# A change to a kernel

A Trainium2 kernel in raw Bass. Each change is traced through the code before it is run; then its result is given, and at the end why.

## The inputs

From the reference program:

~~~python
D_MODEL = 1024
BATCH = 1
SEQ = 256
DEPTH = 1
CHUNK = 64
GLA_HEADS = 4
GLA_DK = 64
GLA_DV = 128
GLA_GATE_RANK = 16
GLA_TAU = 16.0
ATT_HEADS = 8
ATT_DH = 64
IDX_HEADS = 8
IDX_DH = 32
TOPK_MAX = 256
Q_BLOCK = CHUNK
REL_BUCKETS = 32
REL_MAX_DIST = 128
N_GROUPS = 4
EXPERTS_PER_GROUP = 8
N_EXPERTS = N_GROUPS * EXPERTS_PER_GROUP
EXPERT_TOPK = 2
D_EXPERT = 128
EPS = 1e-6
GLA_QK_W = GLA_HEADS * GLA_DK
GLA_V_W = GLA_HEADS * GLA_DV
ATT_W = ATT_HEADS * ATT_DH
IDX_Q_W = IDX_HEADS * IDX_DH
SPLITS = (GLA_QK_W, GLA_QK_W, GLA_V_W, GLA_V_W, GLA_GATE_RANK, ATT_W, ATT_W, ATT_W, IDX_Q_W, IDX_DH, IDX_HEADS, D_MODEL, D_MODEL)
D_IN = 2 * GLA_QK_W + 2 * GLA_V_W + GLA_GATE_RANK + 3 * ATT_W + IDX_Q_W + IDX_DH + IDX_HEADS + 2 * D_MODEL
DEPTH_2 = 2
N_A_LAYERS = DEPTH_2 // 2
N_B_LAYERS = DEPTH_2 - N_A_LAYERS
D_FF = 2816
D_RNN = 1344
N_LRU_BLOCKS = 16
LRU_BLOCK = D_RNN // N_LRU_BLOCKS
CONV_WIDTH = 4
LRU_C = 8.0
N_HEADS = 16
HEAD_DIM = 64
Q_BLOCK_2 = 128
def setup_inputs(seed=0):
    out = dict(first_inputs(seed))
    for name, value in second_inputs(seed + 1).items():
        if name != "x":
            out[name + "_2"] = value
    return out
def setup_inputs(seed=0):
    import zlib
    import numpy as np
    out = dict(_drawn_inputs(seed))
    spreads = {}
    factors = {'g_gla': 4.161,
     'g_q': 8.0,
     'g_k': 8.0,
     'b_re': 8.0,
     'rg_b_a_2': 21.656,
     'rg_b_x_2': 8.0,
     'rel_bias': 3.267,
     'b_rg': 6.391,
     'ffn1_post_g_2': 2.727,
     'ffn2_post_g_2': 3.395,
     'kv_norm_g_2': 2.914}
    for name, (base, spread) in spreads.items():
        noise = np.random.default_rng([zlib.crc32(name.encode()), seed]).standard_normal(out[name].shape)
        drawn = base * np.exp(spread * noise) if base else spread * noise
        out[name] = jnp.asarray(drawn.astype(out[name].dtype))
    for name, factor in factors.items():
        out[name] = (out[name] * factor).astype(out[name].dtype)
    return out
~~~

## The kernel

This version passes the check below. Parts that the changes do not touch are left out, as marked.

~~~python
from contextlib import ExitStack
import numpy as np
import concourse.bass as bass
from concourse import mybir
F32 = mybir.dt.float32
F32R = mybir.dt.float32r
I32 = mybir.dt.int32
ALU = mybir.AluOpType
ACT = mybir.ActivationFunctionType
AX_X = mybir.AxisListType.X
P = 128
D = 1024
T = 256
NT = T // P
KT = D // P
CH = 64
EPS = 1e-6
RING = 6
PIECE = 1024
WID = 512
C_QA, C_KA, C_VA, C_RA, C_AL = 0, 256, 512, 1024, 1536
C_QB, C_KB, C_VB, C_QI, C_KI, C_WI, C_GA = 1552, 2064, 2576, 3088, 3344, 3376, 3384
MIXW = C_GA
D_IN = C_GA + 2 * D
E_N = 32
FF = 2816
FT = FF // P
RNN = 1344
NB, BW = 16, 84
RB, RN, RG = 112, 3, 4
BAND = ((0, 168), (0, 336), (112, 336))
BAND_AT = (0, 168, 448)
# ... lines 33 to 47 left out
        lo, hi = CONST[name]
# ... lines 49 to 61 left out
    for at in (0, 32, 64, 96):
# ... lines 63 to 84 left out
class Plan:
# ... lines 86 to 94 left out
    def step(self, i):
        return 2 if i + 1 < len(self.real) and not self.real[i + 1] else 1
def ffn_flags(n):
    return [True, True, False] + [True] * (3 * n - 2)
PLAN = Plan()
# ... lines 100 to 116 left out
RG_CHUNKS = [(RNN * z + c * WID, min(WID, RNN - c * WID)) for z in (1, 0) for c in range(3)]
HID0 = {"moe": 0, "ffn0": E_N, "ffn1": E_N + FT, "ffn2": E_N + 2 * FT, "ffn3": E_N + 3 * FT}
# ... lines 119 to 121 left out
def two_blocks(nc, A, consts, out):
    with ExitStack() as ctx:
# ... lines 124 to 127 left out
        def over(name, cols, dt, home, at, parts=P):
# ... lines 129 to 131 left out
        ps = ctx.enter_context(nc.psum_tensor("ps", [P, 8, 512], F32))
        raw = sb("raw", [RING, PIECE])
        w_hi = sb("w_hi", [RING, PIECE], F32R)
        w_lo = sb("w_lo", [RING, PIECE], F32R)
        x_res = sb("x_res", [NT, D])
        diag = sb("diag", [NT, P])
        rb = sb("rb", [T])
        xT_both = sb("xT_both", [2, KT, T], F32R)
        xT_hi, xT_lo = xT_both[:, 0], xT_both[:, 1]
        hid_hi = sb("hid_hi", [2, T], F32R)
        hid_lo = sb("hid_lo", [2, T], F32R)
        hid_sil = sb("hid_sil", [4, T])
        hid, sil = hid_sil[:, 0:2, :], hid_sil[:, 2:4, :]
# ... lines 145 to 156 left out
        lo_done = sem("lo_done")
        used = sem("used")
# ... lines 159 to 166 left out
        norm_rb = sem("norm_rb")
        norm_tr = sem("norm_tr")
        gate_scaled = sem("gate_scaled")
# ... lines 170 to 172 left out
        norm_hi = sem("norm_hi")
        xT_ready = sem("xT_ready")
        silu_done = sem("silu_done")
        hid_mul = sem("hid_mul")
        hid_scl = sem("hid_scl")
        hid_cmb = sem("hid_cmb")
        hid_hi_ok = sem("hid_hi_ok")
        hid_ready = sem("hid_ready")
# ... lines 181 to 189 left out
        def sig(name):
            if name not in names:
                names[name] = sem(name)
            return names[name]
        def C(name, rows=P):
            lo, hi = CONST[name]
            return con[0:rows, lo:hi]
        ident = C("ident")
        def ar(at, n, parts=P):
            return arena[0:parts, at:at + n]
        small_at = [0]
        def sm(n):
            at = small_at[0]
# ... lines 203 to 209 left out
        S_BR = sm(36)
        S_SSQ = sm(2)
        S_RSTD = sm(2)
        S_SQRT = sm(2)
        S_YSQRT = sm(2)
        S_WARM = sm(1)
# ... lines 216 to 229 left out
        def s_(at, n=1, parts=P):
            return small[0:parts, at:at + n]
# ... lines 232 to 260 left out
        wr_hi = sb("wr_hi", [KT, 36], F32R)
        wr_lo = sb("wr_lo", [KT, 36], F32R)
        strip_dram = nc.dram_tensor("strip_dram", (8, 384), F32, kind="Internal")
        comb_dram = nc.dram_tensor("comb_dram", (E_N, T), F32, kind="Internal")
        comb_b = ar(0, E_N * T).rearrange("p (e t) -> p e t", e=E_N)
        R_ = E_N * T
        lg = ar(R_, 72).rearrange("p (t c) -> p t c", t=NT)
        combT = ar(R_ + 96, 256)
        lgT = ar(R_ + 1700, 256, 36)
# ... lines 270 to 317 left out
        RB_AT = {1: 1, 2: 2, 4: 3, 5: 4, 7: 5, 8: 6}
# ... lines 319 to 325 left out
        def slot_view(buf, s, kn, cw, parts=P):
            return buf[0:parts, s, 0:kn * cw].rearrange("p (k c) -> p k c", k=kn)
# ... lines 328 to 336 left out
        def col_piece(ph, w, f):
            if ph == "moe":
                return w.rearrange("e (p k) c -> e p k c", p=P)[bass.ds(f, 1)].rearrange("e p k c -> (e p) k c")
            return w.rearrange("(p k) (f c) -> p k f c", p=P, c=P)[:, :, bass.ds(f, 1), :].rearrange("p k f c -> p k (f c)")
        def row_piece(ph, w, f):
            if ph == "moe":
                return w[bass.ds(f, 1)].rearrange("e p c -> (e p) c")
            return w.rearrange("(f p) c -> f p c", p=P)[bass.ds(f, 1)].rearrange("f p c -> (f p) c")
        @block.sync
        def _(sp):
            def piece(i, dst, src, w=None, slot_i=None):
                if w is not None:
                    sp.wait_ge(lo_done, w)
                elif i >= RING:
                    sp.wait_ge(lo_done, i - RING + 1)
                s = (i if slot_i is None else slot_i) % RING
                sp.dma_start(dst(s), src).then_inc(raw_in[s], 16)
            sp.dma_start(con[:, 0:P + 1], consts[:, 0:P + 1]).then_inc(sig("ident_in"), 16)
            for t in range(NT):
                sp.dma_start(x_res[:, t, :], x2[:, t, :]).then_inc((x_in, sig("x1_in"))[t], 16)
# ... lines 357 to 365 left out
            def feed_forward(ph, n):
                wg, wu, wd = moe_w if ph == "moe" else ffn_w[ph]
                b = PLAN.start[ph]
                def square(s):
                    return slot_view(raw, s, KT, P)
                def flat(s):
                    return raw[:, s, :]
                def step(f, last=False):
                    piece(b + 3 * f, square, col_piece(ph, wg, f))
# ... lines 375 to 383 stand in the diff
                    for j in range(2):
                        srcs += [col_piece(ph, wg, fs[j + 1]), col_piece(ph, wu, fs[j + 1]), row_piece(ph, wd, fs[j])]
                    for j in range(6):
                        piece(None, flat if j % 3 == 2 else square, srcs[j], w=w[j], slot_i=b + 6 + j)
                piece(b + 3 * n, flat, row_piece(ph, wd, n - 1))
            w_in = A["w_in"][0]
            for i, (k0, kn) in enumerate(A_KS):
# ... lines 391 to 393 left out
            for c0 in IN_COLS:
                for k0 in range(0, KT, 2):
                    piece(i, lambda s: slot_view(raw, s, 2, WID), chunk_src(w_in, c0, WID, k0, 2))
                    i += 1
                    if i == 6:
                        sp.dma_start(con[:, P + 1:CN], consts[:, P + 1:CN]).then_inc(const_in, 16)
# ... lines 400 to 425 left out
            for t in range(NT):
                for h in range(2):
                    r = slice(h * WID, (h + 1) * WID)
                    sp.wait_ge(x_ready, X_FINAL + 2 * t + h + 1)
                    sp.dma_start(out2[:, t, r], x_res[:, t, r]).then_inc(sig("out_done"), 16)
            sp.wait_ge(sig("out_done"), 64)
        @block.gpsimd
        def _(pool):
# ... lines 434 to 441 left out
            pool.wait_ge(used, 3)
# ... lines 443 to 461 left out
            pool.wait_ge(sig("strip_out"), 16)
            for h in range(8):
                pool.dma_start(bias_rev[:, h, :], bass.AP(strip_dram, 384 * h, [[1, P], [1, T]]))\
                    .then_inc(sig("bias_in"), 16)
# ... lines 466 to 474 stand in the diff
                    pool.wait_ge(post_used, j)
                pool.dma_start(g_post[:], posts[j % 3][j // 3:j // 3 + 1, :].broadcast_to([P, D])).then_inc(post_in, 16)
                if j == 3:
                    pool.wait_ge(sig("fc_ok"), 1)
                    pool.dma_start(fk[64:65, :, :], fn).then_inc(sig("fk_rows"), 16)
                    pool.dma_start(fk[65:66, :, :], C("rows", 16)).then_inc(sig("fk_rows"), 16)
                if j == 4:
                    pool.wait_ge(used, PLAN.start["q"])
                    pool.dma_start(fq[64:65, :, :], C("rows", 16)).then_inc(sig("fq_rows"), 16)
                    pool.dma_start(fq[65:66, :, :], fc).then_inc(sig("fq_rows"), 16)
                if j == 0:
# ... lines 486 to 488 left out
                    for name, w in (("rg_w_a_2", rg_wa), ("rg_w_x_2", rg_wx)):
                        v = A[name][0].rearrange("(g b) i o -> b i g o", b=4)
                        for blk in range(4):
                            for i in range(RN):
                                lo_, hi_ = max(blk * BW, i * RB), min((blk + 1) * BW, (i + 1) * RB)
                                if lo_ < hi_:
                                    at = BAND_AT[i] + blk * BW - BAND[i][0]
# ... lines 496 to 501 left out
        def _(pe):
            def mm3(o, a_hi, a_lo, b_hi, b_lo, start, stop):
                pe.matmul(o, a_hi, b_hi, start=start, stop=False)
                pe.matmul(o, a_hi, b_lo, start=False, stop=False)
                return pe.matmul(o, a_lo, b_hi, start=False, stop=stop)
            zeros = con[:, CONST["adm"][0] + P:CONST["adm"][0] + 2 * P]
            def keep_warm(n, bank, add_zeros=False, cols=T):
                for _ in range(n):
                    pe.matmul(ps[:, bank, 0:cols], zeros if add_zeros else ident, con[:, 0:cols], start=not add_zeros,
                              stop=not add_zeros)
            WARM = {1: (2, 2, 8), 2: (0, 0, 0), 3: (2, 2, 0), 4: (2, 3, 2), 5: (2, 3, 2), 7: (2, 3, 2), 8: (2, 3, 2)}
            def norm_group(n, t, g):
                if n == 0:
                    pe.wait_ge((x_in, sig("x1_in"))[t], 16)
                elif g == 0 and (n < 3 or t and n != 6):
                    pe.wait_ge(x_part, X_PART[n] + t * (n < 3))
                else:
                    pe.wait_ge(x_ready, X_AT[n] - 1 + t)
                v = x_res[:, t, :].rearrange("p (c k) -> p k c", k=KT)
                for k in range(4):
                    m = pe.transpose(ps[:, 4 + 2 * t + g, k * P:(k + 1) * P], v[:, 4 * g + k, :], ident)
                m.then_inc(norm_tr, 1)
# ... lines 524 to 528 left out
            def norm(n):
                for t in range(NT):
                    norm_tile(n, t)
                if n in WARM:
                    keep_warm(WARM[n][2], 3)
            def spread(n, bank):
                pe.wait_ge(norm_diag, 2 * RB_AT[n])
                for t in range(NT):
                    m = pe.matmul(ps[:, bank, t * P:(t + 1) * P], C("ones"), diag[:, t, :], start=True, stop=True)
                m.then_inc(sig("rb_ps"), 1)
            def token_major(i, bank, k0, kn, cw, first, last, kslot=None, xT=(xT_hi, xT_lo)):
                s = i % RING
                pe.wait_ge(lo_done, i + 1)
# ... lines 542 to 548 left out
                m.then_inc(used, PLAN.step(i))
# ... lines 550 to 554 left out
            def channel_major(s, o, step, xT=(xT_hi, xT_lo)):
                hi, lo = slot_view(w_hi, s, KT, P), slot_view(w_lo, s, KT, P)
                for k in range(KT):
                    m = mm3(o, hi[:, k, :], lo[:, k, :], xT[0][:, k, :], xT[1][:, k, :], k == 0, k == KT - 1)
                m.then_inc(used, step)
            def channel_major_wide(s, bank, step, both):
# ... lines 561 to 568 left out
                m.then_inc(used, step)
            def first_pair(n, i, outs, steps):
                views = [(slot_view(w_hi, (i + z) % RING, KT, P), slot_view(w_lo, (i + z) % RING, KT, P)) for z in range(2)]
                norm_tile(n, 0)
                keep_warm(WARM[n][1], 7)
                for z in range(2):
                    pe.wait_ge(lo_done, i + z + 1)
                for g in range(2):
                    norm_group(n, 1, g)
                keep_warm(WARM[n][2], 3)
                for g in range(2):
                    pe.wait_ge(norm_hi, 4 * n + 3 + g)
                    for z, (hi, lo) in enumerate(views):
                        for k in range(4 * g, 4 * g + 4):
                            pe.matmul(outs[z], hi[:, k, :], xT_hi[:, k, :], start=k == 0, stop=False)
                            pe.matmul(outs[z], lo[:, k, :], xT_hi[:, k, :], start=False, stop=False)
                pe.wait_ge(xT_ready, 4 * (n + 1))
                for z, (hi, lo) in enumerate(views):
# ... lines 587 to 593 stand in the diff
                    s = (b + 3 * par) % RING
                    pe.wait_ge(lo_done, i + 1)
                    channel_major_wide(s, 4 + par, 1, both)
                    if between:
                        between()
                    pe.wait_ge(lo_done, i + 2)
                    channel_major_wide((s + 1) % RING, 6 + par, 1, both)
                def up_narrow(i, par, step):
                    s = (b + 3 * par) % RING
                    xT = (both[:, 0], both[:, 1])
                    pe.wait_ge(lo_done, i + 1)
                    channel_major(s, ps[:, 4 + par, 0:T], 1, xT)
                    pe.wait_ge(lo_done, i + 2)
                    channel_major((s + 1) % RING, ps[:, 6 + par, 0:T], step, xT)
                def down(hc, i, par, first, last, s=None, tiles=range(NT)):
                    if s is None:
                        s = (b + 3 * (1 - par) + 2) % RING
                    pe.wait_ge(hid_ready, hc)
                    pe.wait_ge(lo_done, i + 1)
                    for t in tiles:
                        c = slice(t * P, (t + 1) * P)
                        for h in range(2):
                            r = slice(h * WID, (h + 1) * WID)
# ... lines 617 to 633 stand in the diff
                f = n - 2
                up(None, f * 3 + b, 0)
                down(f + c0, f * 3 + b + 2, 1, False, False)
                up_narrow(f * 3 + b + 3, 1, 1)
                s = (b + 3 * n) % RING
                down(c0 + n - 1, b + 3 * n - 1, 0, False, False, tiles=(0,))
# ... lines 640 to 657 left out
            def qk_transposes(z, bank):
                for a4 in range(4):
                    for t in range(NT):
                        c0 = (C_QB, C_KB)[z] + a4 * P
# ... lines 662 to 667 left out
            for t in range(NT):
                pe.wait_ge(xT_ready, 2 * t + 2)
                for i, (k0, kn) in enumerate(A_KS):
                    pe.wait_ge(lo_done, i + 1)
# ... lines 672 to 675 left out
                    if t:
                        m.then_inc(used, 1)
# ... lines 678 to 717 left out
            for a2 in range(2):
                for t in range(NT):
                    at = 4 * a2 + 2 * t
# ... lines 721 to 798 left out
            def branch(j):
# ... lines 800 to 802 left out
                bank = ((2, 0), (6, 4))[z][h]
# ... lines 804 to 836 left out
            def out_half(k, t):
                i = PLAN.start["out"] + k
                s = i % RING
                c = slice(t * P, (t + 1) * P)
                pe.wait_ge(lo_done, i + 1)
                for h in range(2):
                    r = slice(h * WID, (h + 1) * WID)
                    m = mm3(ps[:, 2 * t + h, :], xT_hi[:, k, c], xT_lo[:, k, c], w_hi[:, s, r], w_lo[:, s, r],
                            k == 0, k == KT - 1)
                if t:
                    m.then_inc(used, 1)
                elif k == KT - 1:
                    m.then_inc(sig("out0_done"), 1)
# ... lines 850 to 852 left out
            for t in range(NT):
                out_half(0, t)
            mix_transposes(1)
            for k in (1, 2, 3):
                for t in range(NT):
                    out_half(k, t)
# ... lines 859 to 894 stand in the diff
                if g:
                    pe.wait_ge(sig("r_done"), RN * g)
                for j in range(RN):
                    at = RNN + (RN * g + j) * RB
                    for t in range(NT):
# ... lines 900 to 902 left out
            def gate_transposes(g):
# ... lines 904 to 908 left out
                for j in range(RN):
                    at = (RN * g + j) * RB
# ... lines 911 to 914 left out
            def rg_gates(g):
# ... lines 916 to 918 left out
                for z, w, ready in ((0, rg_wa, "r_ps"), (1, rg_wx, "i_ps")):
# ... lines 920 to 923 left out
                    for j in range(RN):
                        terms = ((0, 1), (1, 0, 2), (2, 1))[j]
                        for i in terms:
                            c1 = min(BAND[i][1], (j + 1) * RB)
                            at = BAND_AT[i] + j * RB - BAND[i][0]
# ... lines 929 to 931 left out
            def rg_out(g, tiles=range(RN), tokens=range(NT)):
                pe.wait_ge(sig("rgm_ok"), g + 1)
                for j in tiles:
# ... lines 935 to 937 left out
                    pe.wait_ge(lo_done, i + 1)
# ... lines 939 to 944 left out
                    if 1 in tokens:
                        m.then_inc(used, 1)
# ... lines 947 to 956 left out
            views = [(slot_view(w_hi, (PLAN.start["rgin"] + q) % RING, 2, WID),
                      slot_view(w_lo, (PLAN.start["rgin"] + q) % RING, 2, WID)) for q in range(4)]
            def rounded(t, g):
                pe.wait_ge(norm_hi, 4 * 3 + 2 * t + g + 1)
                for q in (2 * g, 2 * g + 1):
                    pe.wait_ge(lo_done, PLAN.start["rgin"] + q + 1)
                    for k in range(2):
                        for w in views[q]:
                            pe.matmul(ps[:, t, :], xT_hi[:, 2 * q + k, t * P:(t + 1) * P], w[:, k, :],
                                      start=q == 0 and k == 0 and w is views[q][0], stop=False)
# ... lines 967 to 1133 left out
        def _(act):
# ... lines 1135 to 1139 left out
            def hi(i, cols=PIECE, parts=P):
                if i >= len(PLAN.real) or not PLAN.real[i]:
                    return
                act.wait_ge(raw_in[i % RING], 16 * PLAN.real[i])
                if i >= RING:
                    act.wait_ge(used, i - RING + 1)
                act.activation(w_hi[0:parts, i % RING, 0:cols], raw[0:parts, i % RING, 0:cols], ACT.Copy)\
                    .then_inc(hi_done, PLAN.step(i))
            def gained(n, groups=range(4)):
                for j in groups:
# ... lines 1150 to 1154 left out
                    m.then_inc(norm_hi, 1)
# ... lines 1156 to 1161 left out
            def norm(n, ahead=None):
# ... lines 1163 to 1186 left out
            def spread(n, bank):
                act.wait_ge(sig("rb_ps"), RB_AT[n])
                act.activation(rb[:], ps[:, bank, 0:T], ACT.Copy).then_inc(norm_rb, 1)
            def sqrt_table():
                act.activation(s_(S_WARM), C("eps"), ACT.Sqrt)
            def silu(count, par):
                act.wait_ge(gate_scaled, count)
                act.activation(sil[:, par, :], sil[:, par, :], ACT.Silu).then_inc(silu_done, 1)
            def hi_at(s, w_raw, w_used):
                act.wait_ge(raw_in[s], w_raw)
                act.wait_ge(used, w_used)
# ... lines 1198 to 1210 stand in the diff
                        for j in range(3):
                            off = 3 * par + 3 + j
                            s = (b + off) % RING
                            fill = 16 * PLAN.real[b + 6 + off]
                            hi_at(s, h8 + (fill - 16), i0 + (off - RING + 1))
                        silu(act.snap(f + (c0 + par + 1)), par)
                f = n - 2
                for i in (b + 3 * f + 3, b + 3 * f + 4, b + 3 * f + 5):
                    hi(i)
                silu(c0 + f + 1, f % 2)
                f = n - 1
                hi(b + 3 * n)
                silu(c0 + f + 1, f % 2)
                for i in range(b + 3 * n + 1, b + 3 * n + 1 + 3):
                    hi(i)
            def y_squares(j, w, half):
                sqrt_table()
                for t in range(NT):
                    if t == 0:
                        act.wait_ge(y0_done, half)
                    else:
                        act.wait_ge(used, w)
# ... lines 1233 to 1250 left out
            def evict(c, dst, f=ACT.Copy):
                act.wait_ge(used, 3 + 4 * c)
# ... lines 1253 to 1258 left out
            act.wait_ge(used, 3)
# ... lines 1260 to 1332 left out
            act.activation(s_(S_SP, RT, RB), s_(S_SP, RT, RB), ACT.Exp).then_inc(sig("lam_exp"), 1)
# ... lines 1334 to 1342 left out
            def softmax(h, logit, mins, sums, pbuf, sg, at=0):
                for t in range(NT):
                    c = slice(0, P) if t == 0 else slice(P, 3 * P)
                    act.wait_ge(sig(sg), 2 * (at + h) + t + 1)
# ... lines 1347 to 1349 left out
            def pt_copy(h, src_sg, dst, nbuf, sg, pv_sg, bank, at=0):
                act.wait_ge(sig(src_sg), at + h + 1)
                if h >= nbuf:
                    act.wait_ge(sig(pv_sg), at + h - nbuf + 1)
                act.activation(dst[:, h % nbuf, :], ps[:, bank, 0:384], ACT.Copy).then_inc(sig(sg), 1)
# ... lines 1355 to 1376 left out
            mix_split(0)
            his(53, 54)
            mix_split(1)
            his(55, 56, 57, 58)
            hi(PLAN.start["moe"])
# ... lines 1382 to 1403 stand in the diff
            feed_forward("ffn0", FT)
            y_squares(0, PLAN.start["rgin"], 2)
            norm(3, PLAN.start["rgin"] + 3)
            def rg_his(first, last):
                for q in range(first, last + 1):
# ... lines 1409 to 1413 left out
            def rg_evict(c):
                act.wait_ge(used, PLAN.start["rgin"] + sum(len(k_groups(RG_CHUNKS[q][1])) for q in range(c + 1)))
                if c == 0:
                    act.wait_ge(norm_rstd, R_AT[3])
                c0, cw = RG_CHUNKS[c]
# ... lines 1419 to 1430 left out
            def rg_decays(g):
# ... lines 1432 to 1436 left out
                for j in range(RN):
                    sp_ = s_(S_SP + RN * g + j, 1, RB)
                    act.activation(av[:, j, :], gr[:, j, :], ACT.Exp, scale=sp_).then_inc(act_chain, 1)
# ... lines 1440 to 1446 left out
            def rg_hidden(g):
                act.wait_ge(sig("mul_ok"), g + 1)
                if g == 2:
                    act.wait_ge(used, PLAN.start["rgout"])
                act.activation(m_hi[g], hv[g % 2], ACT.Copy).then_inc(sig("rgm_hi"), 1)
# ... lines 1452 to 1557 left out
        def _(dve):
# ... lines 1559 to 1563 left out
            def lo(i, cols=PIECE, parts=P):
                if i >= len(PLAN.real) or not PLAN.real[i]:
                    return
                dve.wait_ge(hi_done, i + 1)
                s = i % RING
                dve.tensor_tensor(w_lo[0:parts, s, 0:cols], raw[0:parts, s, 0:cols], w_hi[0:parts, s, 0:cols].bitcast(F32),
                                  ALU.subtract).then_inc(lo_done, PLAN.step(i))
# ... lines 1571 to 1595 left out
            def norm(n, ahead=(), first=()):
# ... lines 1597 to 1600 left out
                for j in range(4):
                    t, g = j // 2, j % 2
                    dve.wait_ge(norm_hi, 4 * n + j + 1)
# ... lines 1604 to 1608 left out
                    m.then_inc(xT_ready, 1)
# ... lines 1610 to 1614 left out
                if n != 6:
                    for t in range(NT):
                        row_rsqrt(s_(S_RSTD + t), s_(S_SSQ + t), s_(S_SQRT + t), norm_ssq, norm_sqrt, norm_rstd,
                                  R_AT[n] - 1 + t)
                        if n in RB_AT:
                            dve.tensor_scalar(diag[:, t, :], ident, s_(S_RSTD + t), None, ALU.mult).then_inc(norm_diag, 1)
            def scale_gate(w_used, par, bank, both=None):
                if both is None:
                    dve.wait_ge(used, w_used)
                    dve.tensor_tensor(sil[:, par, :], ps[:, bank, 0:T], rb[:], ALU.mult).then_inc(gate_scaled, 1)
                    return
                dve.wait_ge(used, w_used)
                dve.tensor_reduce(sil[:, par, :], ps[:, bank, :].rearrange("p (a t) -> p t a", a=2), AX_X, ALU.add)\
# ... lines 1628 to 1634 stand in the diff
                    beside()
                dve.wait_ge(hid_scl, cnt)
                if e is not None:
                    dve.tensor_tensor(sil[:, par, :], sil[:, par, :], comb_b[:, bass.ds(e, 1), :].rearrange("p e t -> p (e t)"),
                                      ALU.mult).then_inc(hid_cmb, 1)
                    dve.wait_ge(hid_cmb, cmb)
                if both is None:
                    dve.wait_ge(used, w_used)
                    dve.tensor_tensor(hid[:, par, :], sil[:, par, :], ps[:, bank, 0:T], ALU.mult).then_inc(hid_mul, 1)
                else:
                    dve.wait_ge(used, w_used)
                    dve.tensor_reduce(hid[:, par, :], ps[:, bank, :].rearrange("p (a t) -> p t a", a=2), AX_X, ALU.add)\
                        .then_inc(up_sum, 1)
# ... lines 1648 to 1683 stand in the diff
                            off = 3 * par + 3 + j
                            lo_at((b + off) % RING, i0 + (off + 1))
                            if j == 1:
                                scale_gate(i0 + (3 * par + 1), par, 4 + par, dve.snap(f + (w0 + par)))
                        c = dve.snap(f + (c0 + par + 1))
                        e = dve.snap(f + par) if moe else None
# ... lines 1690 to 1693 left out
            def residual(w, first):
                for t in range(NT):
                    if t == 0:
                        dve.wait_ge(first, 1)
                    else:
                        dve.wait_ge(used, w)
# ... lines 1700 to 1705 left out
            def post_norm(j, w, y0, half):
# ... lines 1707 to 1709 left out
                for t in range(NT):
                    if t == 0:
                        dve.wait_ge(y0_done, y0)
                    else:
                        dve.wait_ge(used, w)
# ... lines 1715 to 1840 left out
            dve.tensor_tensor(wr_lo[:], w_r, wr_hi[:].bitcast(F32), ALU.subtract).then_inc(sig("wr_ok"), 1)
# ... lines 1842 to 1904 left out
            def oa_remainder(z):
                dve.wait_ge(sig("oaT_hi"), z + 1)
                r = slice(4 + 2 * z, 6 + 2 * z)
                dve.tensor_tensor(xT_lo[:, r, :].rearrange("p k t -> p (k t)"), ps[:, 5, :],
                                  xT_hi[:, r, :].rearrange("p k t -> p (k t)").bitcast(F32), ALU.subtract).then_inc(sig("oaT_ok"), 1)
# ... lines 1910 to 1923 left out
            for h in range(2):
                r = slice(h * WID, (h + 1) * WID)
                dve.wait_ge(evicted, 8 + h)
                dve.wait_ge(used, B + 2 * (h + 1))
# ... lines 1928 to 1931 left out
            def mix(h):
                r = slice(h * WID, (h + 1) * WID)
                dve.wait_ge(evicted, 10 + h)
                dve.wait_ge(used, B + 4 + 2 * (h + 1))
# ... lines 1936 to 1952 left out
            lo(PLAN.start["moe"])
            lo(PLAN.start["moe"] + 1)
            residual(PLAN.start["moe"], sig("out0_done"))
            norm(1)
            for q in (3, 4):
# ... lines 1958 to 1964 stand in the diff
            el = lg[:, :, 4:36].rearrange("p t (g e) -> p t g e", g=4)
            def v2(i, n, at=0):
                return rt[i][:, 0:16].rearrange("p (t c) -> p t c", t=NT)[:, :, at:at + n]
            def bc(ap, n):
                return ap.unsqueeze(2).broadcast_to([P, NT, n])
            prio4 = C("prio")[:, 0:4].unsqueeze(1).broadcast_to([P, NT, 4])
# ... lines 1971 to 1978 left out
            dve.tensor_tensor(v2(0, 4), gl, bc(gmax, 4), ALU.subtract).then_inc(sig("rt_g"), 1)
# ... lines 1980 to 1989 left out
            link(dve.tensor_reduce(v1, eg, AX_X, ALU.max))
            o1, o2 = v2(9, 8), v2(12, 8)
            first_of(o1, eg, v1, prio8, 8, v2(13, 8), tb)
            link(dve.scalar_tensor_tensor(v2(14, 8), o1, NEG, eg, ALU.mult, ALU.add))
# ... lines 1994 to 1999 stand in the diff
            link(dve.tensor_scalar(w1, d, 1.0, None, ALU.add))
            link(dve.tensor_tensor(w1, w1, rt[2][:, 0:2], ALU.mult))
            link(dve.reciprocal(w1, w1))
            link(dve.tensor_tensor(w2_, w1, d, ALU.mult))
            link(dve.tensor_tensor(o1, o1, bc(w1, 8), ALU.mult))
            link(dve.tensor_tensor(o2, o2, bc(w2_, 8), ALU.mult))
            link(dve.tensor_tensor(o1, o1, o2, ALU.add))
            for t in range(NT):
                m = dve.tensor_tensor(rt[18 + t][:, 0:32].rearrange("p (g e) -> p g e", g=4),
# ... lines 2009 to 2015 stand in the diff
            def softplus():
                y, s1, s2, acc = (s_(S_SP, RT, RB), s_(S_TMP, RT, RB), s_(S_TMP + 32, RT, RB), s_(S_TMP + 64, RT, RB))
                dve.wait_ge(sig("lam_exp"), 1)
                link(dve.tensor_scalar(s2, y, 2.0, None, ALU.add))
# ... lines 2020 to 2238 left out
~~~

## The check

Each version is built for the chip and then run in the instruction-level simulator with its race detector on. The run must end, and the outputs must be finite and agree with the reference within bounds. A version can fail by a data race, a semaphore race, a deadlock, NaN or inf, wrong values, a read of memory that it has not written, or a refusal by the build. The simulator fills memory that was never written with NaN and refuses most reads of bytes that still belong to an earlier tile.

## Change 1, to the kernel above

~~~diff
--- before.py
+++ after.py
@@ -375,9 +375,17 @@
                     piece(b + 3 * f + 1, square, col_piece(ph, wu, f))
                     if f:
                         piece(b + 3 * f + 2, flat, row_piece(ph, wd, f - 1))
-                step(0)
-                step(1)
-                with sp.Fori(1, n // 2) as g:
+                if ph == "moe":
+                    for f in range(4):
+                        at = b + (0, 3, 5, 7)[f]
+                        piece(at, square, col_piece(ph, wg, f))
+                        piece(at + 1, square, col_piece(ph, wu, f))
+                    for f in range(3):
+                        piece(b + 9 + f, flat, row_piece(ph, wd, f))
+                else:
+                    step(0)
+                    step(1)
+                with sp.Fori(2 if ph == "moe" else 1, n // 2) as g:
                     w = [sp.snap(g * 6 + (b + j - RING + 1)) for j in range(6)]
                     fs = [sp.snap(g * 2 - 1), sp.snap(g * 2), sp.snap(g * 2 + 1)]
                     srcs = []
@@ -466,9 +474,10 @@
             pool.wait_ge(sig("combT_ok"), 1)
             pool.dma_start(comb_dram.ap(), combT[0:E_N, :]).then_inc(sig("comb_out"), 16)
             pool.wait_ge(sig("comb_out"), 16)
-            for e0 in range(2, E_N, 10):
-                pool.dma_start(comb_b[:, e0:e0 + 10, :],
-                               bass.AP(comb_dram, e0 * T, [[0, P], [T, 10], [1, T]])).then_inc(sig("comb_in"), 16)
+            for e0, en in ((2, 4), (6, 12), (18, 14)):
+                pool.dma_start(comb_b[:, e0:e0 + en, :],
+                               bass.AP(comb_dram, e0 * T, [[0, P], [T, en], [1, T]]))\
+                    .then_inc(sig("comb2_in" if e0 == 2 else "comb_in"), 16)
             posts = [A["ffn1_post_g_2"], A["mix_post_g_2"], A["ffn2_post_g_2"]]
             for j in range(6):
                 if j:
@@ -587,7 +596,7 @@
                     for k in range(KT):
                         m = pe.matmul(outs[z], hi[:, k, :], xT_lo[:, k, :], start=False, stop=k == KT - 1)
                     m.then_inc(used, steps[z])
-            def feed_forward(ph, n, after_first, between, after_second=None, both=xT_both, norm_n=None):
+            def feed_forward(ph, n, begin, between, after_second=None, both=xT_both, norm_n=None):
                 b = PLAN.start[ph]
                 c0 = HID0[ph]
                 def up(f, i, par, between=None):
@@ -617,17 +626,20 @@
                             m = mm3(ps[:, 2 * t + h, :], hid_hi[:, par, c], hid_lo[:, par, c],
                                     w_hi[:, s, r], w_lo[:, s, r], first, last)
                     m.then_inc(used if 1 in tiles else sig("half_down") if not last else y0_done, 1)
-                if norm_n is None:
-                    up_narrow(b, 0, PLAN.step(b + 1))
+                if ph == "moe":
+                    begin()
+                    for f in range(3):
+                        down(c0 + f + 1, b + 9 + f, f % 2, f == 0, False, s=(b + 9 + f) % RING)
                 else:
-                    first_pair(norm_n, b, (ps[:, 0, 0:T], ps[:, 1, 0:T]), (1, PLAN.step(b + 1)))
-                if after_first:
-                    after_first()
-                up(1, b + 3, 1, between)
-                if after_second:
-                    after_second()
-                down(c0 + 1, b + 5, 0, True, False)
-                with pe.Fori(2, n - 2, 2) as f:
+                    if norm_n is None:
+                        up_narrow(b, 0, PLAN.step(b + 1))
+                    else:
+                        first_pair(norm_n, b, (ps[:, 0, 0:T], ps[:, 1, 0:T]), (1, PLAN.step(b + 1)))
+                    up(1, b + 3, 1, between)
+                    if after_second:
+                        after_second()
+                    down(c0 + 1, b + 5, 0, True, False)
+                with pe.Fori(4 if ph == "moe" else 2, n - 2, 2) as f:
                     for par in range(2):
                         up(None, f * 3 + (b + 3 * par), par)
                         down(f + (c0 + par), f * 3 + (b + 3 * par + 2), 1 - par, False, False)
@@ -859,36 +871,80 @@
             pe.wait_ge(sig("mixT_ok"), 2)
             for t in range(NT):
                 out_half(4, t)
-            for t in range(NT):
-                for k in (5, 6, 7):
-                    out_half(k, t)
-            norm(1)
-            pe.wait_ge(xT_ready, 8)
-            pe.wait_ge(sig("wr_ok"), 1)
-            for k in range(KT):
-                m = mm3(ps[0:36, 1, 0:T], wr_hi[:, k, :], wr_lo[:, k, :], xT_hi[:, k, :], xT_lo[:, k, :],
-                        k == 0, k == KT - 1)
-            m.then_inc(sig("router_ps"), 1)
+            for k in (5, 6, 7):
+                out_half(k, 0)
+            out_half(5, 1)
+            out_half(6, 1)
+            for g in range(2):
+                norm_group(1, 0, g)
+            out_half(7, 1)
+            def routed(k, xT, w, start, stop):
+                return pe.matmul(ps[0:36, 2, 0:T], w[:, k, :], xT[:, k, :], start=start, stop=stop)
+            def moe_begin():
+                b = PLAN.start["moe"]
+                views = [(slot_view(w_hi, (b + z) % RING, KT, P), slot_view(w_lo, (b + z) % RING, KT, P)) for z in range(2)]
+                keep_warm(WARM[1][1], 7)
+                for g in range(2):
+                    norm_group(1, 1, g)
+                keep_warm(WARM[1][2], 3)
+                pe.wait_ge(sig("wr_ok"), 1)
+                for z in range(2):
+                    pe.wait_ge(lo_done, b + z + 1)
+                def rounded(g):
+                    for z, (hi, lo) in enumerate(views):
+                        for k in range(4 * g, 4 * g + 4):
+                            pe.matmul(ps[:, z, 0:T], hi[:, k, :], xT_hi[:, k, :], start=k == 0, stop=False)
+                            pe.matmul(ps[:, z, 0:T], lo[:, k, :], xT_hi[:, k, :], start=False, stop=False)
+                for g in range(2):
+                    pe.wait_ge(norm_hi, 4 + 3 + g)
+                    for k in range(4 * g, 4 * g + 4):
+                        routed(k, xT_hi, wr_hi, k == 0, False)
+                        routed(k, xT_hi, wr_lo, False, False)
+                    if g == 0:
+                        rounded(0)
+                pe.wait_ge(xT_ready, 8)
+                for k in range(KT):
+                    m = routed(k, xT_lo, wr_hi, False, k == KT - 1)
+                m.then_inc(sig("router_ps"), 1)
+                rounded(1)
+                logit_transposes()
+                for z, (hi, lo) in enumerate(views):
+                    for k in range(KT):
+                        m = pe.matmul(ps[:, z, 0:T], hi[:, k, :], xT_lo[:, k, :], start=False, stop=k == KT - 1)
+                    m.then_inc(used, (1, PLAN.step(b + 1))[z])
+                def one_up(i, bank):
+                    pe.wait_ge(lo_done, i + 1)
+                    channel_major(i % RING, ps[:, bank, 0:T], 1)
+                one_up(b + 3, 5)
+                spread(1, 2)
+                one_up(b + 4, 7)
+                one_up(b + 5, 4)
+                combine_transposes()
+                one_up(b + 6, 6)
+                combine_rows()
+                pe.wait_ge(gate_scaled, 2)
+                one_up(b + 7, 5)
+                pe.wait_ge(hid_mul, 2)
+                one_up(b + 8, 7)
+                pe.wait_ge(sig("comb01_ok"), 1)
             def logit_transposes():
                 pe.wait_ge(sig("lgT_ok"), 1)
                 for t in range(NT):
-                    m = pe.transpose(ps[:, 0, 64 * t:64 * t + 36], lgT[:, t * P:(t + 1) * P], ident[0:36, 0:36])
+                    m = pe.transpose(ps[:, 3, 64 * t:64 * t + 36], lgT[:, t * P:(t + 1) * P], ident[0:36, 0:36])
                 m.then_inc(sig("logits_ps"), 1)
             def combine_transposes():
-                keep_warm(5, 1)
+                pe.wait_ge(norm_rb, RB_AT[1])
                 pe.wait_ge(sig("comb_ok"), 1)
                 for t in range(NT):
                     m = pe.transpose(ps[0:E_N, 2, t * P:(t + 1) * P], rt[18 + t][:, 0:E_N], ident)
                 m.then_inc(sig("combT_ps"), 1)
-                pe.wait_ge(norm_rb, RB_AT[1])
+            def combine_rows():
                 pe.wait_ge(sig("combT_ok"), 1)
                 for e in range(2):
                     m = pe.matmul(ps[:, 3, e * T:(e + 1) * T], C("first", E_N)[:, e * P:(e + 1) * P], combT[0:E_N, :],
                                   start=True, stop=True)
                 m.then_inc(sig("comb01_ps"), 1)
-                keep_warm(8, 1)
-                pe.wait_ge(sig("comb01_ok"), 1)
-            feed_forward("moe", E_N, logit_transposes, lambda: spread(1, 3), combine_transposes)
+            feed_forward("moe", E_N, moe_begin, None)
             feed_forward("ffn0", FT, None, lambda: spread(2, 3), norm_n=2)
             def rec_transposes(g):
                 pe.wait_ge(evicted, EV_RG + (1, 2, 2, 3)[g])
@@ -1198,13 +1254,13 @@
                 act.activation(w_hi[:, s, :], raw[:, s, :], ACT.Copy).then_inc(hi_done, 1)
             def feed_forward(ph, n):
                 b, c0 = PLAN.start[ph], HID0[ph]
-                for f in (0, 1):
+                for f in (0, 1) if ph != "moe" else ():
                     for i in (b + 3 * f + 3, b + 3 * f + 4, b + 3 * f + 5)[0 if f else AHEAD[ph]:]:
                         hi(i)
                     if f == 0 and ph in SPREAD:
                         spread(SPREAD[ph], 3)
                     silu(c0 + f + 1, f)
-                with act.Fori(2, n - 2, 2) as f:
+                with act.Fori(4 if ph == "moe" else 2, n - 2, 2) as f:
                     i0 = act.snap(f * 3 + b)
                     h8 = act.snap(f * 8)
                     for par in range(2):
@@ -1382,22 +1438,38 @@
             hi(PLAN.start["moe"] + 1)
             sqrt_table()
             norm(1)
+            M = PLAN.start["moe"]
+            hi(M + 3)
+            hi(M + 4)
             act.wait_ge(sig("router_ps"), 1)
-            act.activation(lgT, ps[0:36, 1, 0:T], ACT.Copy).then_inc(sig("lgT_ok"), 1)
-            for q in (3, 4, 5):
-                hi(PLAN.start["moe"] + q)
+            act.activation(lgT, ps[0:36, 2, 0:T], ACT.Copy).then_inc(sig("lgT_ok"), 1)
+            hi(M + 5)
+            act.activation(s_(S_WARM), C("eps"), ACT.Exp)
             act.wait_ge(sig("rt_g"), 1)
             for t in range(NT):
                 act.activation(rt[1][:, 8 * t:8 * t + 4], rt[0][:, 8 * t:8 * t + 4], ACT.Exp,
                                accum_out=rt[2][:, t:t + 1]).then_inc(sig("rt_e"), 1)
+            hi(M + 6)
             act.wait_ge(sig("rt_d"), 1)
             act.activation(rt[11][:, 0:2], rt[10][:, 0:2], ACT.Exp).then_inc(sig("rt_e"), 1)
-            spread(1, 3)
+            spread(1, 2)
+            hi(M + 7)
             act.wait_ge(sig("combT_ps"), 1)
             act.activation(combT[0:E_N, :], ps[0:E_N, 2, 0:T], ACT.Copy).then_inc(sig("combT_ok"), 1)
+            hi(M + 8)
+            silu(1, 0)
+            silu(2, 1)
             act.wait_ge(sig("comb01_ps"), 1)
             act.activation(comb_b[:, 0:2, :].rearrange("p e t -> p (e t)"), ps[:, 3, :], ACT.Copy)\
                 .then_inc(sig("comb01_ok"), 1)
+            hi(M + 9)
+            hi(M + 10)
+            silu(3, 0)
+            hi(M + 11)
+            hi(M + 12)
+            silu(4, 1)
+            hi(M + 13)
+            hi(M + 14)
             feed_forward("moe", E_N)
             sqrt_table()
             norm(2, PLAN.start["ffn0"] + 3)
@@ -1628,7 +1700,21 @@
                     .then_inc(gate_sum, 1)
                 dve.wait_ge(gate_sum, both)
                 dve.tensor_tensor(sil[:, par, :], sil[:, par, :], rb[:], ALU.mult).then_inc(gate_scaled, 1)
-            def hidden(w_silu, w_used, par, e, cnt, cmb, bank, beside=None, both=None):
+            def unweighted(f, w_used, bank):
+                dve.wait_ge(silu_done, f + 1)
+                dve.tensor_tensor(sil[:, f, :], sil[:, f, :], rb[:], ALU.mult).then_inc(hid_scl, 1)
+                dve.wait_ge(hid_scl, f + 1)
+                dve.wait_ge(used, w_used)
+                dve.tensor_tensor(hid[:, f, :], sil[:, f, :], ps[:, bank, 0:T], ALU.mult).then_inc(hid_mul, 1)
+            def weighted(f):
+                dve.wait_ge(hid_mul, f + 1)
+                dve.tensor_tensor(hid[:, f, :], hid[:, f, :], comb_b[:, f, :], ALU.mult).then_inc(hid_cmb, 1)
+                dve.wait_ge(hid_cmb, f + 1)
+                dve.tensor_copy(hid_hi[:, f, :], hid[:, f, :]).then_inc(hid_hi_ok, 1)
+                dve.wait_ge(hid_hi_ok, f + 1)
+                dve.tensor_tensor(hid_lo[:, f, :], hid[:, f, :], hid_hi[:, f, :].bitcast(F32), ALU.subtract)\
+                    .then_inc(hid_ready, 1)
+            def hidden(w_silu, w_used, par, e, cnt, cmb, bank, beside=None, both=None, free=None):
                 dve.wait_ge(silu_done, w_silu)
                 dve.tensor_tensor(sil[:, par, :], sil[:, par, :], rb[:], ALU.mult).then_inc(hid_scl, 1)
                 if beside:
@@ -1648,36 +1734,56 @@
                     dve.wait_ge(up_sum, both)
                     dve.tensor_tensor(hid[:, par, :], sil[:, par, :], hid[:, par, :], ALU.mult).then_inc(hid_mul, 1)
                 dve.wait_ge(hid_mul, cnt)
+                if free is not None:
+                    dve.wait_ge(used, free)
                 dve.tensor_copy(hid_hi[:, par, :], hid[:, par, :]).then_inc(hid_hi_ok, 1)
                 dve.wait_ge(hid_hi_ok, cnt)
                 dve.tensor_tensor(hid_lo[:, par, :], hid[:, par, :], hid_hi[:, par, :].bitcast(F32), ALU.subtract)\
                     .then_inc(hid_ready, 1)
             def feed_forward(ph, n, norm_n, beside=None, low=False):
                 b, c0, moe = PLAN.start[ph], HID0[ph], ph == "moe"
-                w0 = c0 - 2 * list(HID0).index(ph)
-                pre = 2 if moe else 0
+                w0 = c0 - 2 * list(HID0).index(ph) - 3
                 def step(f, pieces, beside=None):
                     for i in pieces[:2]:
                         lo(i)
                     if f == 0:
                         dve.wait_ge(norm_rb, RB_AT[norm_n])
                     banks = (0, 1) if low and f == 0 else (4 + f % 2, 6 + f % 2)
-                    wide = w0 + f if 0 < f < n - 1 else None
+                    wide = w0 + f if (3 if moe else 0) < f < n - 1 else None
                     scale_gate(b + 3 * f + 1, f % 2, banks[0], wide)
                     for i in pieces[2:]:
                         lo(i)
                     c = c0 + f + 1
                     hidden(c, b + 3 * f + 2, f % 2, f if moe else None, c, f + 1, banks[1], beside, wide)
-                if pre:
-                    step(0, [b + 5])
+                if moe:
+                    dve.wait_ge(norm_rb, RB_AT[1])
+                    scale_gate(b + 1, 0, 0)
+                    scale_gate(b + 4, 1, 5)
+                    lo(b + 7)
+                    unweighted(0, b + 3, 1)
+                    unweighted(1, b + 5, 7)
+                    lo(b + 8)
+                    lo(b + 9)
+                    dve.wait_ge(sig("comb01_ok"), 1)
+                    weighted(0)
+                    weighted(1)
+                    lo(b + 10)
+                    scale_gate(b + 6, 0, 4)
+                    lo(b + 11)
+                    dve.wait_ge(sig("comb2_in"), 16)
+                    hidden(3, b + 7, 0, 2, 3, 3, 6, free=b + 10)
+                    lo(b + 12)
+                    scale_gate(b + 8, 1, 5)
+                    lo(b + 13)
+                    hidden(4, b + 9, 1, 3, 4, 4, 7, free=b + 11)
+                    lo(b + 14)
+                    dve.wait_ge(sig("comb_in"), 32)
                 else:
                     step(0, [b + 3, b + 4, b + 5][AHEAD[ph]:])
-                step(1, [b + 6, b + 7, b + 8])
+                    step(1, [b + 6, b + 7, b + 8])
                 if beside:
                     beside()
-                if moe:
-                    dve.wait_ge(sig("comb_in"), 48)
-                with dve.Fori(2, n - 2, 2) as f:
+                with dve.Fori(4 if moe else 2, n - 2, 2) as f:
                     i0 = dve.snap(f * 3 + b)
                     for par in range(2):
                         for j in range(3):
@@ -1958,7 +2064,7 @@
                 lo(PLAN.start["moe"] + q)
             dve.wait_ge(sig("logits_ps"), 1)
             for t in range(NT):
-                m = dve.scalar_tensor_tensor(lg[:, t, :], ps[:, 0, 64 * t:64 * t + 36], s_(S_RSTD + t), s_(S_BR, 36),
+                m = dve.scalar_tensor_tensor(lg[:, t, :], ps[:, 3, 64 * t:64 * t + 36], s_(S_RSTD + t), s_(S_BR, 36),
                                              ALU.mult, ALU.add)
             link(m)
             gl = lg[:, :, 0:4]
@@ -1994,6 +2100,7 @@
             link(dve.tensor_reduce(vv2, v2(14, 8), AX_X, ALU.max))
             first_of(o2, v2(14, 8), vv2, prio8, 8, v2(13, 8), tb)
             dve.tensor_tensor(rt[10][:, 0:2], vv2, v1, ALU.subtract).then_inc(sig("rt_d"), 1)
+            lo(PLAN.start["moe"] + 5)
             dve.wait_ge(sig("rt_e"), 3)
             d = rt[11][:, 0:2]
             w1, w2_ = rt[15][:, 0:2], rt[15][:, 8:10]
@@ -2009,7 +2116,7 @@
                                       o1[:, t].unsqueeze(1).broadcast_to([P, 4, 8]),
                                       v2(4, 4)[:, t].unsqueeze(2).broadcast_to([P, 4, 8]), ALU.mult)
             m.then_inc(sig("comb_ok"), 1)
-            dve.wait_ge(sig("comb01_ok"), 1)
+            lo(PLAN.start["moe"] + 6)
             feed_forward("moe", E_N, 1)
             residual(PLAN.start["ffn0"], y0_done)
             norm(2, ahead=(PLAN.start["ffn0"] + 3,))
~~~

### Trace

1. Hunks in order.
- sync: moe pieces become gate/up 0..3 at b+0,1,3,4,5,6,7,8 and down 0..2 at b+9..11; Fori starts at g=2.
- gpsimd: comb_b loads become experts 2-5 (`comb2_in`), 6-17 and 18-31 (`comb_in`).
- PE `feed_forward`: `begin` replaces `after_first`; moe runs three downs, then Fori from f=4.
- PE body: out_half order; `moe_begin` with router in bank 2, logits in bank 3, spread in bank 2, gate/up in banks 0,1,5,7,4,6,5,7.
- ACT: loop from 4; hi(M+3..14), silu 1..4, Exp warm-up, spread from bank 2.
- DVE: `unweighted`, `weighted`, `free`, w0 minus 3, written-out moe prologue, loop from 4, logits from bank 3, lo(M+5), lo(M+6).

2. Piece numbering. `ffn_flags` leaves only b+2 unreal. The prologue fills 0,1,3..11, which is 8 gate/up plus 3 down. The loop at g=2 has `w = g*6 + (b+j-5)`, so it covers indices b+12..b+17: gate 4, up 4, down 3, gate 5, up 5, down 4. At g=15 it ends at b+95 with down 30, and b+96 is down 31. PE `up(None, f*3+b)` at f=4 takes b+12 in slot b%6, and down(4) takes b+14 with par 1, slot b+2, equal to (b+14)%6. These agree.

3. `used` count. The pair adds 1 and PLAN.step(b+1)=2, giving b+3. The six `one_up` calls give b+4..b+9 and the three downs b+10..b+12. The DVE waits are b+1 (bank 0), b+4 (bank 5), b+3 (bank 1), b+5 (bank 7), b+6 (bank 4), b+7 (bank 6), b+8 (bank 5) and b+9 (bank 7). Each equals index+1 of the piece that fills that bank, except b+3, which includes the empty slot.

4. Can norm_group(1,0,g) ahead of out_half(7,1) corrupt xT? ACT writes xT_hi at t=0 columns after these transposes; out_half(7,1) reads `c` = 128:256. All t=0 reads precede the transposes, and the Trainium skill's TensorE page states that MATMULs complete in program order. The t=1 columns are rewritten only after norm_group(1,1,g), issued after out_half(7,1). Disjoint or ordered.
Can it deadlock? It needs residual tile 0, which waits `out0_done`, given by out_half(7,0). DVE does lo(moe), lo(moe+1) first; hi(moe+1) needs used moe-4, i.e. k=3 at t=1, issued earlier. The residual body is left out; the t=0 threshold is one below that for t=1.

5. PSUM at the start. keep_warm(8, 3) overwrites the out result in bank 3, but norm_group(1,1,1) waited for x_ready of tile 1. Banks 0,1,2 are written after the same wait. keep_warm(2,7) comes after `mixT_ok` 2 and after tile 0's residual; the mix bank lines are left out, and nothing printed reads bank 7 there. Router group in bank 2: start only at k=0 wr_hi, stop at k=7 of the xT_lo pass; the open groups in banks 0 and 1 are different zero regions, so no has_written bit is lost. norm_hi 7 and 8 are 4n+3+g for n=1.

6. Banks 2 and 3. ACT copies bank 2 to lgT; `logit_transposes` waits lgT_ok, so spread(1,2) is safe. ACT copies bank 2 to rb, raises norm_rb; `combine_transposes` waits it. combT is copied; `combine_rows` waits combT_ok and overwrites bank 3, whose logits DVE read before comb_ok. ACT reads bank 3; PE waits comb01_ok before down(0). Closed.

7. Banks 4..7. xT_ready 8 frees all four from the norm readers. Bank 5 is reused at b+7 after gate_scaled 2; bank 7 at b+8 after hid_mul 2. Bank 4 at b+12 waits lo_done b+13, and lo(b+12) is issued after scale_gate(b+6, 0, 4), which reads bank 4, and after hidden(3). Bank 6 at b+13 waits later still. Banks 0 and 1 are freed by hid_ready 1.

8. Buffers. sil[0] is rewritten by scale_gate(b+6) after weighted(0) waited hid_mul 1; sil[1] by scale_gate(b+8) after hid_mul 2. hid_hi[0] for f=2 waits used b+10 (down 0 done); hid_hi[1] waits b+11. For f=4, used b+14 lies after down(2) on PE. hid[:,0] is rewritten after hid_hi_ok 2, given by an op later than hid_lo[0]'s read on the FIFO. Comb rows: 0,1 by comb01_ok; 2,3 by comb2_in 16; 4..31 by comb_in 32, two DMAs of 16, with 4 and 5 in the earlier load.

9. Counts. hid_scl, hid_mul, hid_hi_ok, hid_ready and silu_done reach 4 before the loop; hid_cmb goes 1,2,3,4. gate_sum: the first wide step is f=4, w0+4=1; f=30 gives 27. For ffn0 f=1: 32-2-3+1 = 28, which is next. The `both` argument in the loop's hidden call is left out; `step` uses w0 for both.

10. Deadlock walk.
- ACT: hi(M+3), hi(M+4), router copy, hi(M+5), exps. hi(M+6) needs used M+1, which PE gives after logit_transposes, needing only lgT_ok.
- DVE: lo(M+5) follows rt_d; comb_ok, lo(M+6), norm_rb, gates. ACT reaches spread after rt_d; PE has issued spread with no wait beyond norm_diag and lo b+4.
- PE one_up(b+6) needs lo(M+6), which needs hi(M+6) only. combine_rows needs combT_ok, behind hi(M+7), used M+2: met.
- gate_scaled 2 needs used b+4: met. hid_mul 2 needs silu 1,2 behind hi(M+8), used M+3: met. comb01 follows; hi(M+9) needs M+4.
- DVE lo(b+9) waits for hi(M+9), which sits behind comb01_ps; PE produced that in combine_rows before any wait on hid_mul. No cycle.
- silu(3) needs scale_gate(b+6), issued before lo(b+11). hidden(3) needs used b+10: down(0) needs lo b+9 and hid_ready 1. silu(4) needs scale_gate(b+8), placed before lo(b+13). hidden(4) needs used b+11: down(1), with lo(b+10) and hid_ready 2. hi(M+13), hi(M+14) need M+8, M+9.
- Loop f=4: hi(b+15) needs used b+10, raw fill 32+fill-16, one refill beyond b+9: correct. hi(b+17) needs b+12: down(2) needs hid_ready 3. Closed.

11. Legality. Exp on s_(S_WARM) writes a scratch value like the Sqrt warm-ups. Router output is 36 rows by 256 fp32, inside one bank. `weighted` reads SBUF operands starting at partition 0. The ffn0 call passes None and the spread lambda in the `begin` and `between` places, keeping its meaning; calls for ffn1..3 are left out.

12. Weighing. No printed line leads to a fault. The riskiest new access is the rewrite of hid_hi[:,0] for expert 2 while down(0) may read it, closed by `dve.wait_ge(used, free)` with b+10. The remaining risk is in omitted lines: mix banks, the residual body and later feed_forward calls. The forecast is a pass.

Verdict before the run: it passes the check (chance of passing: 86 in 100).

### Result

The version passed the check. It also gave the right result on a Trainium2 chip.

## Why change 1 passed

A near version failed with a semaphore race:

~~~text
SemaphoreRace: DVE (I-7795) waits for semaphore $154 comb_in >= 16, which can be met by Pool (I-723) (incremented it to 16) and also by Pool (I-725) (incremented it to 48): on hardware the wait may pass after either.
~~~

From that version to this one:

~~~diff
--- before.py
+++ after.py
@@ -477,5 +477,6 @@
             for e0, en in ((2, 4), (6, 12), (18, 14)):
                 pool.dma_start(comb_b[:, e0:e0 + en, :],
-                               bass.AP(comb_dram, e0 * T, [[0, P], [T, en], [1, T]])).then_inc(sig("comb_in"), 16)
+                               bass.AP(comb_dram, e0 * T, [[0, P], [T, en], [1, T]]))\
+                    .then_inc(sig("comb2_in" if e0 == 2 else "comb_in"), 16)
             posts = [A["ffn1_post_g_2"], A["mix_post_g_2"], A["ffn2_post_g_2"]]
             for j in range(6):
@@ -1770,5 +1771,5 @@
                     scale_gate(b + 6, 0, 4)
                     lo(b + 11)
-                    dve.wait_ge(sig("comb_in"), 16)
+                    dve.wait_ge(sig("comb2_in"), 16)
                     hidden(3, b + 7, 0, 2, 3, 3, 6, free=b + 10)
                     lo(b + 12)
@@ -1777,5 +1778,5 @@
                     hidden(4, b + 9, 1, 3, 4, 4, 7, free=b + 11)
                     lo(b + 14)
-                    dve.wait_ge(sig("comb_in"), 48)
+                    dve.wait_ge(sig("comb_in"), 32)
                 else:
                     step(0, [b + 3, b + 4, b + 5][AHEAD[ph]:])
~~~

The place most easily broken is expert 2's early read of `comb_b`. `hidden(3, b + 7, 0, 2, 3, 3, 6, free=b + 10)` reads row 2, which comes with the load of rows 2 to 5, while the loads of rows 6 to 17 and 18 to 31 may still be in flight. The near version put all three loads on `comb_in` and waited for 16. The message says that wait can be met by Pool I-723, which raised the count to 16, or by I-725, which raised it to 48; most likely these are the first and third loads.

The deciding rule is in the message and in the Trainium skill's DMA page: DMAs from one engine need not complete in order, and with a semaphore shared by DMAs that nothing orders an intermediate value does not tell which bytes have landed. Now `comb2_in` receives one increment of 16 and is waited for at 16. `comb_in` receives two, 32 in all, and is waited for only at 32 before `dve.Fori(4 if moe else 2, n - 2, 2)`. Each wait needs every increment of its semaphore. Before the change one wait for 48 took the full total of three loads, which protected it.

This version ran correctly on the chip; the near version on a chip is not run.

The trace in hindsight. The forecast was right. Step 8 decided the load order: "2,3 by comb2_in 16" and two loads of 16 for `comb_in` 32. It never said why one shared semaphore would fail, and step 12 ranked `hid_hi[:,0]` as the riskiest access instead.

One phrase in step 8 is false: "4..31 by comb_in 32". `comb_in` covers rows 6 to 31, and rows 4 and 5 come with `comb2_in`; the same sentence half corrects this. Among the numbers that hold are `used` b+12 after the prologue and `gate_sum` 27 then 28.

Steps 4, 5, 9 and 11 leaned on left-out lines: the residual body, the mix banks, the loop's `both` argument and the later calls. The result settles those doubts for this version in the checker.

To carry over. When a change adds an early wait for one of several DMAs that share a semaphore, check that the wait demands every increment on that semaphore that is ordered neither after the wait nor after the increments it counts; without such an order a partial count does not name which DMA has landed.
